# A change to a kernel

A Trainium2 kernel in raw Bass. Each change is traced through the code before it is run; then its result is given, and at the end why.

## The inputs

From the reference program:

~~~python
D_MODEL = 1024
BATCH = 1
SEQ = 512
DEPTH = 2
DEC_BATCH = 8
DEC_SEQ = 1
PAST_LEN = 2048
PAGE_SIZE = 128
N_HEADS = 8
N_KV_HEADS = 2
KV_GROUP = N_HEADS // N_KV_HEADS
ATTN_WIDTH = D_MODEL // 2
HEAD_DIM = ATTN_WIDTH // N_HEADS
ROPE_THETA = 500000.0
N_IDX_HEADS = 8
IDX_DIM = 64
TOPK_MAX = 256
Q_BLOCK = 128
POOL_WINDOWS = (2, 4, 8, 16)
N_POOL_GROUPS = len(POOL_WINDOWS)
POOL_WIDTH = D_MODEL - ATTN_WIDTH
POOL_GROUP_DIM = POOL_WIDTH // N_POOL_GROUPS
POOL_BUF = max(POOL_WINDOWS) - 1
D_FF = 2816
CONV_WIDTH = 3
RMS_EPS = 1e-6
SPLIT_SIZES = (ATTN_WIDTH, N_KV_HEADS * HEAD_DIM, N_KV_HEADS * HEAD_DIM,
               N_IDX_HEADS * IDX_DIM, IDX_DIM, N_IDX_HEADS, POOL_WIDTH)
IN_WIDTH = sum(SPLIT_SIZES)
kernel_name = "hymba_dsa_pool_convffn_step"
_drawn_inputs = setup_inputs
def setup_inputs(seed: int = 0) -> dict:
    key = jax.random.key(seed)
    ks = jax.random.split(key, 24)
    n_pages = PAST_LEN // PAGE_SIZE
    n_phys = (DEC_BATCH * n_pages * 5) // 4
    f32 = jnp.float32
    nrm = lambda k, shape, s=1.0: jax.random.normal(k, shape, f32) * s
    gain = lambda k: 1.0 + 0.05 * jax.random.normal(k, (DEPTH, D_MODEL), f32)
    page_table = jax.random.permutation(ks[7], n_phys)[:DEC_BATCH * n_pages].reshape(DEC_BATCH, n_pages).astype(jnp.int32)
    return {
        'x_prompt': nrm(ks[0], (BATCH, SEQ, D_MODEL)),
        'x_sample': nrm(ks[1], (DEC_BATCH, DEC_SEQ, D_MODEL)),
        'cache_k': nrm(ks[2], (DEPTH, n_phys, PAGE_SIZE, N_KV_HEADS, HEAD_DIM)),
        'cache_v': nrm(ks[3], (DEPTH, n_phys, PAGE_SIZE, N_KV_HEADS, HEAD_DIM)),
        'cache_idx_k': nrm(ks[4], (DEPTH, n_phys, PAGE_SIZE, IDX_DIM)),
        'state_pool': nrm(ks[5], (DEPTH, DEC_BATCH, POOL_BUF, POOL_WIDTH)),
        'state_conv': nrm(ks[6], (DEPTH, DEC_BATCH, CONV_WIDTH - 1, D_FF)),
        'page_table': page_table,
        'g_pre_mix': gain(ks[8]),
        'w_in': nrm(ks[9], (DEPTH, D_MODEL, IN_WIDTH), D_MODEL ** -0.5),
        'w_pool': nrm(ks[10], (DEPTH, N_POOL_GROUPS, POOL_GROUP_DIM, POOL_GROUP_DIM), POOL_GROUP_DIM ** -0.5),
        'pool_scale': 1.0 + 0.1 * nrm(ks[11], (DEPTH, POOL_WIDTH)),
        'w_out': nrm(ks[12], (DEPTH, D_MODEL, D_MODEL), D_MODEL ** -0.5),
        'g_post_mix': gain(ks[13]),
        'g_pre_ffn': gain(ks[14]),
        'w_gate': nrm(ks[15], (DEPTH, D_MODEL, D_FF), D_MODEL ** -0.5),
        'w_val': nrm(ks[16], (DEPTH, D_MODEL, D_FF), D_MODEL ** -0.5),
        'conv_w': nrm(ks[17], (DEPTH, CONV_WIDTH, D_FF), 0.5),
        'conv_b': nrm(ks[18], (DEPTH, D_FF), 0.02),
        'w_down': nrm(ks[19], (DEPTH, D_FF, D_MODEL), D_FF ** -0.5),
        'g_post_ffn': gain(ks[20]),
    }
def setup_inputs(seed=0):
    import zlib
    import numpy as np
    out = dict(_drawn_inputs(seed))
    spreads = {}
    factors = {'conv_b': 2.801}
    for name, (base, spread) in spreads.items():
        noise = np.random.default_rng([zlib.crc32(name.encode()), seed]).standard_normal(out[name].shape)
        drawn = base * np.exp(spread * noise) if base else spread * noise
        out[name] = __import__('jax').numpy.asarray(drawn.astype(out[name].dtype))
    for name, factor in factors.items():
        out[name] = (out[name] * factor).astype(out[name].dtype)
    return out
~~~

## The kernel

This version passes the check below. Parts that the changes do not touch are left out, as marked.

~~~python
from contextlib import ExitStack
import numpy as np
import concourse.bass as bass
from concourse import mybir
F32 = mybir.dt.float32
BF16 = mybir.dt.bfloat16
I32 = mybir.dt.int32
ALU = mybir.AluOpType
ACT = mybir.ActivationFunctionType
AX = mybir.AxisListType
P = 128
D_MODEL, SEQ, DEPTH, NB = 1024, 512, 2, 8
PAST, PAGE = 2048, 128
N_PHYS = 160
N_HEADS, HD = 8, 64
TOPK_P, TOPK_S = 128, 256
WINDOWS = (2, 4, 8, 16)
POOL_BUF = 15
D_FF = 2816
EPS = 1e-6
ROPE_THETA = 500000.0
Q0, K0, V0, QI0, KI0, XP0, IN_WIDTH = 0, 512, 640, 768, 1280, 1352, 1864
KD = D_MODEL // P
NF = D_FF // P
TOK = SEQ + NB
HT = TOK // 2
NT = SEQ // P
NPG = PAST // PAGE
NPP = NPG // 2
KVW = 328
NEG = -3.0e38
TAKEN = -3.3e38
KEYS_BEFORE = {1: 0, 2: 256, 3: 640}
KEYS_ALL = 1152
_CONST = [("ident", P), ("ones", P), ("cosT", TOK), ("sinT", TOK), ("cosN", 40), ("sinN", 40), ("rot", P),
# ... lines 36 to 42 left out
NCONST = _n
def constants():
    c = np.zeros((P, NCONST), np.float32)
    def put(name, a, rows=P):
        lo, hi = CO[name]
        c[:rows, lo:hi] = a
# ... lines 49 to 55 left out
    ct, st, rot = np.ones((P, TOK)), np.zeros((P, TOK)), np.zeros((P, P))
# ... lines 57 to 91 left out
    lo, hi = CO["bits"]
# ... lines 93 to 96 left out
QI_T, XP_T, Q_T, PM_T, WO_T, GV_T = 0, 4, 8, 12, 16, 24
DN_T = GV_T + 2 * NF
TILES = DN_T + KD
EVAC_GATE = 24
EVAC_DN = EVAC_GATE + NF
EVACS = EVAC_DN + KD
C_WO, C_GV = 8, 12
C_DN = C_GV + NF
CHUNKS = C_DN + KD
CHUNK_DMAS = {0: 3, 1: 1, 2: 1, 3: 1, 4: 1, 5: 4, 6: 4, 7: 1, 8: 3, 9: 3, 10: 3, 11: 3}
def dmas_before(c):
    return sum(CHUNK_DMAS.get(i, 2 if i < C_DN else 1) for i in range(c % 2, c + 1, 2))
SLOT_DMAS = (dmas_before(CHUNKS - 2), dmas_before(CHUNKS - 1))
UNITS = NT * N_HEADS
BITS = 31
def build(nc, A, O, scratch):
    ctx = ExitStack()
    class Signal:
        def __init__(self, name, per):
            self.sem, self.per = ctx.enter_context(nc.semaphore(name)), per
        def __call__(self, rnd, n):
            return self.sem, rnd * self.per + n
    class Steps(Signal):
        def begin(self, rnd):
            self.rnd, self.n = rnd, 0
        def add(self, ins):
            ins.then_inc(self.sem, 1)
            self.n += 1
        def last(self):
            return self(self.rnd, self.n)
        def end(self):
            assert self.n == self.per, (self.sem, self.n)
    with ctx:
        def sb(name, shape, dt=F32):
            return ctx.enter_context(nc.sbuf_tensor(name, shape, dt))
        C = sb("C", [P, NCONST])
        def const(name, rows=P):
            lo, hi = CO[name]
            return C[0:rows, lo:hi]
# ... lines 136 to 142 left out
        W = sb("W", [P, 2, NF * P])
        vec_rows = sb("vec_rows", [P, P])
        V = sb("V", [P, P])
# ... lines 146 to 148 left out
        NAT = sb("NAT", [P, 5, KVW])
# ... lines 150 to 152 left out
        WI = sb("WI", [P, 5, 8])
        QQ = sb("QQ", [P, 8 * TOK])
        qiT = QQ[:, 0:4 * TOK].rearrange("p (k t) -> p k t", k=4)
        qT = QQ[:, 4 * TOK:].rearrange("p (k t) -> p k t", k=4)
        conv_rows = QQ[0:16, 0:D_FF]
        QZ = sb("QZ", [P, 2, TOK])
        SQ = sb("SQ", [P, 4, TOK])
        RB = SQ[:, :, 0:SEQ]
        SQ0 = SQ[:, 0, :]
        ix = SQ0[0:16, 0:256].rearrange("p (w b i) -> p w b i", w=2, b=NB)
        ixf = SQ0[0:16, 256:384].rearrange("p (b i) -> p b i", b=NB)
        ixi = SQ0[0:16, 384:512].bitcast(I32).rearrange("p (b i) -> p b i", b=NB)
        sc2 = SQ[:, 1, 0:P]
        pT2 = SQ[:, 1, P:2 * P].rearrange("p (t c) -> p t c", t=2)
        QC = sb("QC", [P, 2, TOK])
        TS = sb("TS", [P, TOK])
        rstd = sb("rstd", [P, TOK])
        SEL = sb("SEL", [P, 3 * KEYS_ALL])
        SCT, WK, NOT = (SEL[:, i * KEYS_ALL:(i + 1) * KEYS_ALL] for i in range(3))
        M8 = sb("M8", [P, 8])
        XPb = sb("XPb", [P, 4, POOL_BUF + SEQ])
        XS = sb("XS", [P, 4, NB])
        G = SEL[:, 0:2 * 522].rearrange("p (a t) -> p a t", a=2)
        CV = SEL[:, 1044:1044 + 2 * TOK].rearrange("p (a t) -> p a t", a=2)
        GE = SEL[:, 2084:2084 + 2 * TOK].rearrange("p (a t) -> p a t", a=2)
        CVO = QQ[32:42, 0:D_FF]
        POUT, POUT2 = QZ[0:15, 0, 0:512], QZ[0:NB, 1, 0:512]
        S, S2, J, J2, SA, PA = (yR[0:64, 6144 + 257 * i:6401 + 257 * i] for i in range(6))
        posI = yR[:, 7686:8070].bitcast(I32).rearrange("p (a c) -> p a c", a=3)
        IK = yR[:, 0:64 * P].rearrange("p (j d) -> p j d", j=64)
        KG = yR[:, 0:16 * P].rearrange("p (j d) -> p j d", j=16)
        VG = yR[:, 2048:4096].rearrange("p (j d) -> p j d", j=16)
        KTS = yR[:, 4096:6144].rearrange("p (j d) -> p j d", j=16)
        DIFF = yR[:, 8192:8192 + 4 * TOK].rearrange("p (g t) -> p g t", g=4)
        OA = yR[:, 8192:9216].bitcast(BF16).rearrange("p (c i) -> p c i", i=16)
        OB = yR[:, 9216:11264].bitcast(BF16).rearrange("p (c w i) -> p c w i", w=2, i=16)
        LA = moR[:, 0:4 * 527].rearrange("p (g t) -> p g t", g=4)
        LB = moR[:, 2108:2108 + 3 * 527].rearrange("p (g t) -> p g t", g=3)
        KIS = moR[:, 0:1024].rearrange("p (a t) -> p a t", a=2)
        SW = moR[:, 1024:2048]
        ARS = moR[:, 0:1024].rearrange("p (a t) -> p a t", a=2)
        ARP = moR[:, 1024:3072].rearrange("p (a t) -> p a t", a=4)
        ART = moR[:, 3072:4096].rearrange("p (a t) -> p a t", a=2)
        att = sb("att", [P, 4, 4])
        PT = sb("PT", [P, NB, NPG], I32)
# ... lines 198 to 210 left out
        IDX = sb("IDX", [P, NB, 2], I32)
# ... lines 212 to 215 left out
        ps = ctx.enter_context(nc.psum_tensor("ps", [P, 8, 512], F32))
        def main(g):
            return ps[:, 2 * (g % 2):2 * (g % 2) + 2, 0:HT]
        def halves(ap):
            return ap.rearrange("p (f t) -> p f t", f=2)
# ... lines 221 to 242 left out
        evac = Signal("evac", EVACS)
# ... lines 244 to 251 left out
        sel_ready = Signal("sel_ready", 3)
# ... lines 253 to 260 left out
        sT_mm = Signal("sT_mm", 2)
        sT_ev = Signal("sT_ev", 1)
# ... lines 263 to 311 left out
        passed = {e.engine: Signal(f"passed{i}", 0) for i, e in
                  enumerate((nc.sync, nc.gpsimd, nc.tensor, nc.scalar, nc.vector))}
        ffn_step = Steps("ffn_step", 4)
        pool_step = Signal("pool_step", 1)
        def gain(a, k):
            return V[:, 8 * a + k:8 * a + k + 1]
        G_PRE_MIX, G_POST_MIX, G_PRE_FFN, G_POST_FFN = range(4)
        def wslot(c):
            return W[:, c % 2, :]
        def pair_w(c):
            return wslot(c)[:, 0:2048].rearrange("p (k n) -> p k n", k=KD)
        x_rows = yR[:, 0:NT * D_MODEL].rearrange("p (t d) -> p t d", t=NT)
        xs_rows = yR[0:NB, 4096:4096 + D_MODEL]
        def wait_alone(eng, sem, value):
            eng.wait_ge(sem, value)
            eng.sem_inc(passed[eng.engine].sem, 1)
        block = ctx.enter_context(nc.Block())
        @block.sync
        def _(sp):
            sp.dma_start(C[:, :], A["consts"]).then_inc(const_in.sem, 16)
            sp.dma_start(PT[:, :, :].rearrange("p b j -> p (b j)"),
                         A["page_table"].rearrange("b j -> (b j)").partition_broadcast(P)).then_inc(const_in.sem, 16)
            sp.dma_start(x_rows, A["x_prompt"][0].rearrange("(t p) d -> p t d", p=P)).then_inc(x_in.sem, 16)
            sp.dma_start(xs_rows, A["x_sample"][:, 0, :]).then_inc(x_in.sem, 16)
            def layer(l):
                w_in = A["w_in"][l].rearrange("(k p) n -> p k n", p=P)
                def load(c):
                    s = w_in_slot[c % 2].sem
                    if c == 0:
                        d = wslot(0)[:, 0:KD * KVW].rearrange("p (k n) -> p k n", k=KD)
                        sp.dma_start(d[:, :, 0:128], w_in[:, :, K0:K0 + 128]).then_inc(s, 16)
                        sp.dma_start(d[:, :, 128:200], w_in[:, :, KI0:KI0 + 72]).then_inc(s, 16)
                        sp.dma_start(d[:, :, 200:328], w_in[:, :, V0:V0 + 128]).then_inc(s, 16)
# ... lines 345 to 418 left out
                def gate_value(i, slot):
                    d = W[:, slot, 0:2048].rearrange("p (a k n) -> p a k n", a=2, k=KD)
                    for a, name in enumerate(("w_gate", "w_val")):
                        sp.dma_start(d[:, a], A[name][l].rearrange("(k p) (i n) -> p k i n", p=P, n=P)[:, :, i, :]
                                     ).then_inc(w_in_slot[slot].sem, 16)
# ... lines 424 to 450 left out
        def _(gp):
# ... lines 452 to 456 left out
            def cos_part(l, j):
                wait_alone(gp, *evac(l, (QI_T if j < 4 else Q_T - 4) + j + 1))
                if j >= 2:
                    wait_alone(gp, *rope_done(l, j - 1))
                nc.gpsimd.tensor_tensor(QC[:, j % 2, :], QZ[:, j % 2, :], const("cosT"), ALU.mult
                                        ).then_inc(qc_ready.sem, 1)
            def add_updates(l, at):
                for k in range(KD):
                    wait_alone(gp, *upd(l, at + k + 1))
                    nc.gpsimd.tensor_tensor(xT[:, k, :], xT[:, k, :], mo[:, k, :], ALU.add
                                            ).then_inc(x_ready.sem, 1)
            def layer(l):
# ... lines 469 to 476 left out
                for j in range(4):
                    cos_part(l, j)
                wait_alone(gp, *evac(l, Q_T))
                wait_alone(gp, *stok_ready(l, 2))
                wait_alone(gp, *sdot_mm(l, 17))
# ... lines 482 to 514 left out
        def _(pe):
# ... lines 516 to 526 left out
            def squares(l, n, k):
                for f in range(2):
                    last = mm(ps[:, 4 + f, 0:HT], ones, SQ[:, k % 4, f * HT:(f + 1) * HT],
                              start=(k == 0), stop=(k == KD - 1))
                last.then_inc(sq_used.sem, 1)
            def arrived(l, c):
                pe.wait_ge(*w_in_slot[c % 2](l, 16 * dmas_before(c)))
            def product(g, lhsT, rhs, nk, extras=None, before=None):
                for k in range(nk):
                    if before:
                        before(k)
                    for f in range(2):
                        last = mm(ps[:, 2 * (g % 2) + f, 0:HT], lhsT(k), rhs[:, k, f * HT:(f + 1) * HT],
                                  start=(k == 0), stop=(k == nk - 1))
                    if extras and k % 2 == 1 and k < nk - 1:
                        extras.pop(0)()
                last.then_inc(tile_done.sem, 1)
                if extras:
                    extras.pop(0)()
            def layer(l):
# ... lines 547 to 561 left out
                for t in range(5):
                    m, bank = (P, t) if t < NT else (NB, 6)
                    pe.wait_ge(*(evac(l, 0) if t < NT else prep_ev(l, 3)))
                    for k in range(KD):
                        if t == 0:
# ... lines 567 to 569 left out
                    last.then_inc(kv_mm.sem, 1)
                def tile8(g, c, u, rhs=hT, **kw):
                    product(g, lambda k: pair_w(c)[:, k, u * P:(u + 1) * P], rhs, KD, **kw)
                def partner(j):
                    pe.wait_ge(*evac(l, (QI_T if j < 4 else Q_T - 4) + j + 1))
                    if j == 0:
                        pe.wait_ge(*kv_ev(l, 5))
                        pe.wait_ge(*kt_ev(l, 4))
                    elif j == 4:
                        pe.wait_ge(*sw_used(l, 8))
                    else:
                        pe.wait_ge(*rot_used(l, j))
                    for f in range(2):
                        last = mm(ps[:, 6 + f, 0:HT], const("rot"), QZ[:, j % 2, f * HT:(f + 1) * HT],
                                  start=True, stop=True)
                    last.then_inc(rot_mm.sem, 1)
                for j in range(4):
                    if j % 2 == 0:
                        arrived(l, 1 + j // 2)
                    pe.wait_ge(*(kv_ev(l, 2 + 2 * j) if j < 2 else evac(l, j - 1)))
                    tile8(QI_T + j, 1 + j // 2, j % 2)
                    if j == 1:
# ... lines 592 to 606 left out
                for d in range(24):
# ... lines 608 to 614 left out
                    mm(ps[:, 4 + d % 2, 0:P * (t + 1)], qiT[rows, h // 2, t * P:(t + 1) * P],
                       kiT[rows, 0:P * (t + 1)], start=True, stop=True).then_inc(dot_mm.sem, 1)
                pe.wait_ge(*rot_used(l, 4))
                mm(ps[:, 6, 0:32], const("swap"), qiT[:, 0:4, SEQ:TOK], start=True, stop=True
                   ).then_inc(qib_mm.sem, 1)
                pe.wait_ge(*wd_ready(l, 1))
                mm(ps[:, 7, 0:64], ones[0:8, :], wdiag[:, :, :].rearrange("p b h -> p (b h)"),
                   start=True, stop=True).then_inc(qib_mm.sem, 1)
                def page_products(g):
                    pe.wait_ge(*pg_ev(l, g + 1))
                    for i in range(4):
                        q = 4 * g + i
                        last = mm(ps[:, 6 + q // 32, 16 * (q % 32):16 * (q % 32) + 16],
                                  KIS[:, g % 2, i * P:(i + 1) * P], qib[:, q // NPP, :], start=True, stop=True)
                    last.then_inc(sdot_mm.sem, 1)
                pe.wait_ge(*pages_in(l, 16 * 64))
                for g in range(16):
                    pe.wait_ge(*(dot_relu(l, 23 + g) if g < 2 else pg_ev(l, g - 1)))
                    for i in range(4):
                        last = turn(ps[:, 4 + g % 2, i * P:(i + 1) * P], IK[:, 4 * g + i, :], ident)
                    last.then_inc(pg_mm.sem, 1)
                    if g == 1:
                        pe.wait_ge(*qib_ev(l, 5))
                    if g >= 1:
                        page_products(g - 1)
                page_products(15)
                mm(ps[0:NB, 4, 0:64], kiT[0:64, SEQ:TOK], qib[0:64, :, 0:8], start=True, stop=True
                   ).then_inc(sdot_mm.sem, 1)
                for j in range(4):
                    if j % 2 == 0:
                        arrived(l, 3 + j // 2)
                    pe.wait_ge(*evac(l, XP_T + j - 1))
                    tile8(XP_T + j, 3 + j // 2, j % 2)
                def scores_turned():
                    wait_alone(pe, *stok_ready(l, 2))
                    for e in range(2):
                        last = turn(ps[0:64, 4, e * P:(e + 1) * P], sTok[:, e:P:2], ident)
                    last.then_inc(sT_mm.sem, 1)
                    mm(ps[0:64, 5, 0:1], const("newrow", 8), snew[:, :], start=True, stop=True
                       ).then_inc(sT_mm.sem, 1)
                def count(s):
                    def go():
                        wait_alone(pe, *cnt_ready(l, s + 1))
                        mm(ps[0:64, 4 + s % 2, 300:301], const("same", 64), (cntB if s % 2 else cntA),
                           start=True, stop=True).then_inc(cnt_mm.sem, 1)
                    return go
                extras = [scores_turned] + [count(s) for s in range(1 + BITS)]
                for j in range(4):
                    if j % 2 == 0:
                        arrived(l, 5 + j // 2)
                    pe.wait_ge(*evac(l, Q_T + j - 1))
                    tile8(Q_T + j, 5 + j // 2, j % 2, extras=extras)
                    if j >= 1:
                        partner(3 + j)
                partner(7)
                pe.wait_ge(*rot_used(l, 8))
                for g in range(4):
                    turn(ps[0:15, 6, g * P:(g + 1) * P], XPb[:, g, 512:527], ident)
                for g in range(4):
                    last = turn(ps[0:NB, 7, g * P:(g + 1) * P], XS[:, g, :], ident)
                last.then_inc(pout_mm.sem, 1)
                arrived(l, 7)
                wp = wslot(7)[:, 0:512].rearrange("p (g d) -> p g d", g=4)
                for g in range(4):
                    pe.wait_ge(*evac(l, PM_T + g - 1))
                    pe.wait_ge(*diff_ready(l, 2 * g + 2))
                    for f in range(2):
                        last = mm(ps[:, 2 * (g % 2) + f, 0:HT], wp[:, g, :], DIFF[:, g, f * HT:(f + 1) * HT],
                                  start=True, stop=True)
                    last.then_inc(tile_done.sem, 1)
                    for _ in range(3):
                        if extras:
                            extras.pop(0)()
                while extras:
                    extras.pop(0)()
                def pick_a():
                    wait_alone(pe, *pick_ready(l, 2))
                    wait_alone(pe, *evac(l, WO_T))
                    mm(ps[0:64, 3, 0:1], const("same", 64), cntA, start=True, stop=True).then_inc(pick_mm.sem, 1)
                    mm(ps[0:64, 3, 1:2], const("below", 64), cntB, start=True, stop=True).then_inc(pick_mm.sem, 1)
                def pick_b():
                    wait_alone(pe, *pick_ready(l, 3))
                    mm(ps[0:64, 3, 2:3], const("below", 64), cntA, start=True, stop=True).then_inc(pick_mm.sem, 1)
                    mm(ps[0:64, 3, 3:4], const("newto", 64), J[:, 256:257], start=True, stop=True
                       ).then_inc(pick_mm.sem, 1)
                def pick_c():
                    wait_alone(pe, *pick_ready(l, 4))
                    for g in range(2):
                        last = turn(ps[:, 3, P + 64 * g:P + 64 * g + 64], S2[:, g * P:(g + 1) * P],
                                    ident[0:64, 0:64])
                    last.then_inc(pos_mm.sem, 1)
                def pick_d():
                    wait_alone(pe, *hot_ready(l, 1))
                    for b in range(NB):
                        for g in range(2):
                            for pp in range(NPP):
                                c = 64 * g + NPP * b + pp
                                last = mm(ps[0:16, 3, 256 + 32 * b:288 + 32 * b], OA[:, c, :],
                                          OB[:, c, :, :].rearrange("p w i -> p (w i)"),
                                          start=(g == 0 and pp == 0), stop=(g == 1 and pp == NPP - 1))
                    last.then_inc(list_mm.sem, 1)
                picks = {1: pick_a, 3: pick_b, 5: pick_c, 9: pick_d}
                def scores(i):
                    t, h = divmod(i, N_HEADS)
                    rows = slice(64 * (h // 4), 64 * (h // 4) + 64)
                    if i == 0:
                        pe.wait_ge(*rope_done(l, 8))
                        pe.wait_ge(*evac(l, WO_T))
                    if i >= 3:
                        pe.wait_ge(*qk_used(l, i - 2))
                    mm(ps[:, i % 3, 0:P * (t + 1)], qT[rows, h % 4, t * P:(t + 1) * P],
                       kT[rows, 0:P * (t + 1)], start=True, stop=True).then_inc(qk_mm.sem, 1)
                def turn_probs(i):
                    t = i // N_HEADS
                    pe.wait_ge(*prob_ready(l, i + 1))
                    if i >= 2:
                        pe.wait_ge(*pt_ev(l, i - 1))
                    for kt in range(t + 1):
                        last = turn(ps[:, 4 + i % 2, kt * P:(kt + 1) * P], ARP[:, i % 4, kt * P:(kt + 1) * P], ident)
                    last.then_inc(pt_mm.sem, 1)
# ... lines 735 to 773 left out
                mm(ps[0:64, 3, 400:408], qb[:, :, :].rearrange("p b h -> p (b h)"), kT[:, SEQ:TOK],
                   start=True, stop=True).then_inc(qs_mm.sem, 1)
                wait_alone(pe, *sp_ready(l, 2))
                for t in range(2):
# ... lines 778 to 792 left out
                for m in range(KD):
                    if m % 2 == 0:
                        arrived(l, C_WO + m // 2)
                    if m >= 2:
                        pe.wait_ge(*evac(l, WO_T + m - 1))
                        squares(l, 1, m - 2)
                    tile8(WO_T + m, C_WO + m // 2, m % 2)
                for k in (6, 7):
                    pe.wait_ge(*evac(l, WO_T + k + 1))
                    squares(l, 1, k)
                for k in range(KD):
                    pe.wait_ge(*sq_ready(l, KD + k + 1))
                    squares(l, 2, k)
                def gate_value(i, r, u, first):
# ... lines 807 to 809 left out
                    def h_there(k):
                        pe.wait_ge(*h_ready(l, KD + k + 1))
                    pe.wait_ge(*evac(l, i + EVAC_GATE))
                    product(0, lambda k: w[:, 0, k, :], hT, KD, before=h_there if first and u == 0 else None)
                    if first and u == 0:
                        pe.wait_ge(*evac(l, GV_T))
                    else:
                        pe.wait_ge(*val_used(l, i))
                    product(1, lambda k: w[:, 1, k, :], hT, KD)
                    pe.wait_ge(*evac(l, i + EVAC_GATE + 1))
                    if not first:
                        pe.wait_ge(*co_ev(l, i - 1))
# ... lines 822 to 827 left out
                for m in range(KD):
                    arrived(l, C_DN + m)
                    if m < 2:
                        pe.wait_ge(*val_used(l, NF))
                        pe.wait_ge(*evac(l, EVAC_DN))
                    else:
                        pe.wait_ge(*evac(l, EVAC_DN + m - 1))
                        squares(l, 3, m - 2)
                    c = C_DN + m
                    product(DN_T + m, lambda k: wslot(c)[:, k * P:(k + 1) * P], yT, NF)
                for k in (6, 7):
                    pe.wait_ge(*evac(l, EVAC_DN + k + 1))
                    squares(l, 3, k)
            with pe.Fori(0, DEPTH) as l:
# ... lines 842 to 853 left out
        def _(act):
            def copy(out, in_):
                return nc.scalar.activation(out, in_, ACT.Copy)
# ... lines 857 to 861 left out
            def roots(l, n):
                for f in range(2):
                    act.wait_ge(*var_ready(l, 2 * n + f + 1))
                    r = rstd[:, f * HT:(f + 1) * HT]
                    nc.scalar.activation(r, r, ACT.Sqrt).then_inc(root_ready.sem, 1)
            def squares_of_x(l, n):
                for k in range(KD):
                    act.wait_ge(*x_ready(l, 4 * n + k + 1))
                    if k >= 4:
                        act.wait_ge(*sq_used(l, KD * n + k - 3))
                    nc.scalar.activation(SQ[:, k % 4, :], xT[:, k, :], ACT.Square).then_inc(sq_ready.sem, 1)
            def output_tile(l, n, g, k):
                act.wait_ge(*tile_done(l, g + 1))
                if k >= 4:
                    act.wait_ge(*sq_used(l, KD * n + k - 3))
                copy(halves(mo[:, k, :]), main(g))
                nc.scalar.activation(halves(SQ[:, k % 4, :]), main(g), ACT.Square).then_inc(evac.sem, 1)
            def layer(l):
                act.wait_ge(*prep_mm(l, 1))
# ... lines 881 to 891 left out
                def q_copy(j, g):
                    act.wait_ge(*tile_done(l, g + 1))
                    if j >= 2:
                        act.wait_ge(*rot_mm(l, j - 1))
                        act.wait_ge(*qc_ready(l, j - 1))
                    copy(halves(QZ[:, j % 2, :]), main(g)).then_inc(evac.sem, 1)
                q_copy(0, QI_T)
                q_copy(1, QI_T + 1)
# ... lines 900 to 920 left out
                heads = "p b (j two) -> p two j b"
                lo, hi = slice(0, 64), slice(64, 128)
                low = q[lo, :, 0:8].rearrange(heads, two=2)
                high = q[hi, :, 8:16].rearrange(heads, two=2)
                swapped = ps[:, 6, 0:32].rearrange("p (j b) -> p j b", j=4)
                copy(low[:, 0], qiT[lo, :, SEQ:TOK]).then_inc(qib_ev.sem, 1)
                copy(low[:, 1], swapped[lo]).then_inc(qib_ev.sem, 1)
                copy(high[:, 1], qiT[hi, :, SEQ:TOK]).then_inc(qib_ev.sem, 1)
                copy(high[:, 0], swapped[hi]).then_inc(qib_ev.sem, 1)
                act.wait_ge(*qib_mm(l, 2))
                copy(wbc[:, :, :].rearrange("p b h -> p (b h)"), ps[:, 7, 0:64]).then_inc(qib_ev.sem, 1)
                for g in range(16):
                    act.wait_ge(*pg_mm(l, g + 1))
                    if g >= 2:
                        act.wait_ge(*sdot_mm(l, g - 1))
                    copy(KIS[:, g % 2, :], ps[:, 4 + g % 2, :]).then_inc(pg_ev.sem, 1)
                for j in range(4):
                    act.wait_ge(*tile_done(l, XP_T + j + 1))
                    X = ps[:, 2 * (j % 2):2 * (j % 2) + 2, :]
                    copy(XPb[:, j, POOL_BUF:POOL_BUF + HT], X[:, 0, 0:HT])
                    copy(XPb[:, j, POOL_BUF + HT:], X[:, 1, 0:SEQ - HT])
                    copy(XS[:, j, :], X[:, 1, SEQ - HT:HT]).then_inc(evac.sem, 1)
                act.wait_ge(*sT_mm(l, 1))
                copy(S[:, 0:256].rearrange("p (r e) -> p e r", e=2),
                     ps[0:64, 4, 0:256].rearrange("p (e r) -> p e r", e=2)).then_inc(sT_ev.sem, 1)
                for j in range(4):
                    q_copy(4 + j, Q_T + j)
                act.wait_ge(*pout_mm(l, 1))
                act.wait_ge(*qc_ready(l, 8))
                copy(POUT[0:15, :], ps[0:15, 6, :])
                copy(POUT2[:, :], ps[0:NB, 7, :]).then_inc(pout_ev.sem, 1)
                for g in range(4):
                    act.wait_ge(*tile_done(l, PM_T + g + 1))
                    nc.scalar.activation(halves(hT[:, 4 + g, :]), main(g), ACT.Copy, scale=V[:, 32 + g:33 + g]
                                         ).then_inc(evac.sem, 1)
                act.wait_ge(*rope_done(l, 8))
                copy(qb[lo, :, 0:4].rearrange("p b j -> p j b"), qT[lo, :, SEQ:TOK]).then_inc(qib_ev.sem, 1)
                copy(qb[hi, :, 4:8].rearrange("p b j -> p j b"), qT[hi, :, SEQ:TOK]).then_inc(qib_ev.sem, 1)
                def exponentials(i):
                    n = P * (1 + i // N_HEADS)
                    act.wait_ge(*neg_max(l, i + 1))
                    if i >= 4:
                        act.wait_ge(*pt_mm(l, i - 3))
                    a = att[:, i % 4, :]
                    nc.scalar.activation(ARP[:, i % 4, 0:n], ARS[:, i % 2, 0:n], ACT.Exp, bias=a[:, 0:1],
                                         accum_out=a[:, 1:2]).then_inc(exp_done.sem, 1)
                def probs_copied(i):
                    n = P * (1 + i // N_HEADS)
                    act.wait_ge(*pt_mm(l, i + 1))
                    if i >= 2:
                        act.wait_ge(*pv_mm(l, i - 1))
                    copy(ART[:, i % 2, 0:n], ps[:, 4 + i % 2, 0:n]).then_inc(pt_ev.sem, 1)
# ... lines 973 to 1009 left out
                def gate_tile(i, u, first):
                    act.wait_ge(*tile_done(l, i * 2 + GV_T + 1))
                    if not first:
                        act.wait_ge(*conv_done(l, i - 1))
                        act.wait_ge(*co_mm(l, i - 1))
                    copy(halves(G[:, u, 2:522]), main(0)).then_inc(evac.sem, 1)
                    act.wait_ge(*conv_done(l, i + 1))
                    if not first:
# ... lines 1018 to 1040 left out
        def _(dve):
# ... lines 1042 to 1054 left out
            def inverse_root(l, n):
                dve.wait_ge(*sq_used(l, KD * (n + 1)))
                for f in range(2):
                    ts(rstd[:, f * HT:(f + 1) * HT], ps[:, 4 + f, 0:HT], 1.0 / D_MODEL, EPS, ALU.mult, ALU.add
                       ).then_inc(var_ready.sem, 1)
                for f in range(2):
                    r = rstd[:, f * HT:(f + 1) * HT]
                    dve.wait_ge(*root_ready(l, 2 * n + f + 1))
                    nc.vector.reciprocal(r, r).then_inc(rstd_ready.sem, 1)
                dve.wait_ge(*rstd_ready(l, 2 * n + 2))
            def normed(l, n, a):
                inverse_root(l, n)
                for k in range(KD):
                    stt(hT[:, k, :], xT[:, k, :], gain(a, k), rstd[:, :], ALU.mult, ALU.mult).then_inc(h_ready.sem, 1)
            def update(l, n, a):
                inverse_root(l, n)
                for k in range(KD):
                    stt(mo[:, k, :], mo[:, k, :], gain(a, k), rstd[:, :], ALU.mult, ALU.mult).then_inc(upd.sem, 1)
            def layer(l):
                st = dve_step
                st.begin(l)
                def then_wait(ins):
                    st.add(ins)
                    wait_alone(dve, *st.last())
                dve.wait_ge(*prep_ev(l, 3))
                normed(l, 0, G_PRE_MIX)
# ... lines 1081 to 1088 left out
                st.add(tt(r4[2], x2, c, ALU.mult))
                then_wait(tt(r4[3], x1, s, ALU.mult))
                tt(x1, r4[0], r4[1], ALU.subtract)
                tt(x2, r4[2], r4[3], ALU.add).then_inc(nat_ready.sem, 1)
                ts(WI[:, :, :], NAT[:, :, 192:200], 8 ** -0.5, None, ALU.mult).then_inc(nat_ready.sem, 1)
                dve.wait_ge(*nat_ready(l, 2))
                tt(wdiag[:, :, :], WI[0:8, 4, :].unsqueeze(1).broadcast_to([8, NB, 8]),
                   ident[0:8, 0:8].unsqueeze(2).broadcast_to([8, NB, 8]), ALU.mult).then_inc(wd_ready.sem, 1)
                def rope(j):
                    dst = qiT[:, j, :] if j < 4 else qT[:, j - 4, :]
                    dve.wait_ge(*rot_mm(l, j + 1))
                    if j:
                        dve.wait_ge(*rope_done(l, j))
                    tt(halves(TS[:, :]), ps[:, 6:8, 0:HT], halves(const("sinT")), ALU.mult).then_inc(rot_used.sem, 1)
                    dve.wait_ge(*rot_used(l, j + 1))
                    dve.wait_ge(*qc_ready(l, j + 1))
                    tt(dst, TS[:, :], QC[:, j % 2, :], ALU.add).then_inc(rope_done.sem, 1)
                for j in range(4):
                    rope(j)
                for d in range(24):
                    t, h = 1 + d // 8, d % 8
                    n = P * (t + 1)
                    sc = SCT[:, KEYS_BEFORE[t]:KEYS_BEFORE[t] + n]
                    dve.wait_ge(*dot_relu(l, d + 1))
                    if h:
                        dve.wait_ge(*dot_acc(l, d))
                    stt(sc, RB[:, d % 4, 0:n], WI[:, t, h:h + 1],
                        sc if h else const("mask")[:, 384 - P * t:384 - P * t + n],
                        ALU.mult, ALU.add).then_inc(dot_acc.sem, 1)
                wait_alone(dve, *dot_acc(l, 24))
                def choose(t, r):
                    lo, n = KEYS_BEFORE[t], P * (t + 1)
                    left = (SCT if r == 0 else WK)[:, lo:lo + n]
                    then_wait(nc.vector.max(M8[:, :], left))
                    then_wait(nc.vector.match_replace(WK[:, lo:lo + n], M8[:, :], left, TAKEN))
                    if r == TOPK_P // 8 - 1:
                        tt(NOT[:, lo:lo + n], WK[:, lo:lo + n], SCT[:, lo:lo + n], ALU.is_ge
                           ).then_inc(sel_ready.sem, 1)
                for t in (1, 2):
                    for r in range(TOPK_P // 8):
                        choose(t, r)
                dve.wait_ge(*sdot_mm(l, 17))
                dve.wait_ge(*qib_ev(l, 5))
                for b in range(NB):
                    stt(SW[:, P * b:P * b + P].rearrange("p (j h) -> p j h", h=8),
                        ps[:, 6 + b // 4, P * (b % 4):P * (b % 4) + P].rearrange("p (j h) -> p j h", h=8), 0.0,
                        wbc[:, b:b + 1, :].broadcast_to([P, 16, 8]), ALU.max, ALU.mult).then_inc(sw_used.sem, 1)
                stt(sdot[:, :], ps[0:8, 4, 0:64], 0.0, wdiag[:, :, :].rearrange("p b h -> p (b h)"),
                    ALU.max, ALU.mult).then_inc(sw_used.sem, 1)
                dve.wait_ge(*sw_used(l, 9))
                nc.vector.tensor_reduce(sTok[:, :], SW.rearrange("p (c h) -> p c h", h=8), AX.X, ALU.add
                                        ).then_inc(stok_ready.sem, 1)
                nc.vector.tensor_reduce(snew[:, :], sdot[:, :], AX.X, ALU.add).then_inc(stok_ready.sem, 1)
                cand = candI[:, 0:1].bitcast(F32)
                thr = cols[:, 7:8]
                def count(s):
                    src, by = (S, 0.0) if s == 0 else (S2, cand)
                    ts(J[:, :], src[:, :], by, None, ALU.is_ge, ALU.add, accum_out=(cntB if s % 2 else cntA)
                       ).then_inc(cnt_ready.sem, 1)
                def counted(s):
                    return ps[0:64, 4 + s % 2, 300:301]
                def bits_start():
                    dve.wait_ge(*sT_ev(l, 1))
                    dve.wait_ge(*sT_mm(l, 2))
                    then_wait(tt(S[:, 256:257], ps[0:64, 5, 0:1], const("newneg", 64), ALU.add))
                    count(0)
                def bits_sign():
                    dve.wait_ge(*cnt_mm(l, 1))
                    then_wait(ts(cols[:, 8:9], counted(0), float(TOPK_S), -2.0, ALU.is_lt, ALU.mult))
                    st.add(ts(sgn, cols[:, 8:9], 1.0, None, ALU.add))
                    then_wait(ts(kth, cols[:, 8:9], -(PAST + 1 - 2 * TOPK_S + 1) / 2.0, float(TOPK_S),
                                 ALU.mult, ALU.add))
                    st.add(ts(S2[:, 0:256], S[:, 0:256], sgn, None, ALU.mult))
                    st.add(stt(S2[:, 256:257], ps[0:64, 5, 0:1], sgn, const("newneg", 64), ALU.mult, ALU.add))
                    then_wait(nc.vector.tensor_copy(candI[:, 0:1], const("bits", 64).bitcast(I32)[:, 30:31]))
                    count(1)
                def bit(s):
                    b = BITS - s
                    bits = const("bits", 64).bitcast(I32)
                    dve.wait_ge(*cnt_mm(l, s + 1))
                    then_wait(ts(candI[:, 1:2], counted(s), kth, float(1 << b), ALU.is_lt, ALU.mult))
                    if b:
                        then_wait(stt(candI[:, 0:1], candI[:, 1:2], bits[:, b - 1:b], candI[:, 0:1],
                                      ALU.bitwise_or, ALU.bitwise_xor))
                        count(s + 1)
                    else:
                        then_wait(tt(candI[:, 0:1], candI[:, 1:2], candI[:, 0:1], ALU.bitwise_xor))
                        then_wait(tt(thr, cand, sgn, ALU.mult))
                steps = [bits_start, bits_sign] + [lambda s=s: bit(s) for s in range(1, BITS + 1)]
                def pooled(g):
                    w = WINDOWS[g]
                    res = (LA[:, 0], LB[:, 0], LA[:, 2], LB[:, 2])[g]
                    edge = const("edge")[:, POOL_BUF * g:POOL_BUF * (g + 1)]
                    if g == 0:
                        dve.wait_ge(*sums_ready(l, 4))
                        dve.wait_ge(*evac(l, Q_T))
                    then_wait(tt(res[:, 15:30], res[:, 15:30], edge, ALU.mult))
                    stt(DIFF[:, g, 0:SEQ], res[:, 15:527], 1.0 / w, XPb[:, g, 15:527], ALU.mult, ALU.subtract
                        ).then_inc(diff_ready.sem, 1)
                    stt(DIFF[:, g, SEQ:TOK], XS[:, g, :], 1.0 / w - 1.0, prevs[:, 8 * g:8 * g + 8],
                        ALU.mult, ALU.add).then_inc(diff_ready.sem, 1)
                for r in range(TOPK_P // 8):
                    choose(3, r)
                    for _ in range(2):
                        if steps:
                            steps.pop(0)()
                    for j in {4: (4,), 6: (5,), 7: (6, 7)}.get(r, ()):
                        rope(j)
                    if r == 7:
                        for g in range(4):
                            pooled(g)
                while steps:
                    steps.pop(0)()
                def pick_a():
                    ts(J[:, :], S[:, :], thr, None, ALU.is_gt, ALU.add, accum_out=cntA).then_inc(pick_ready.sem, 1)
                    ts(J2[:, :], S[:, :], thr, None, ALU.is_equal, ALU.add, accum_out=cntB
                       ).then_inc(pick_ready.sem, 1)
                def pick_b():
                    dve.wait_ge(*pick_mm(l, 2))
                    dve.wait_ge(*pick_ready(l, 2))
                    st.add(ts(need, ps[0:64, 3, 0:1], -1.0, float(TOPK_S), ALU.mult, ALU.add))
                    then_wait(nc.vector.tensor_copy(offs, ps[0:64, 3, 1:2]))
                    then_wait(nc.vector.tensor_tensor_scan(S2[:, :], J2[:, :], J2[:, :], offs, ALU.add, ALU.bypass))
                    then_wait(stt(S2[:, :], S2[:, :], need, J2[:, :], ALU.is_le, ALU.mult))
                    then_wait(tt(J[:, :], J[:, :], S2[:, :], ALU.add))
                    ts(J2[:, 0:256], J[:, 0:256], 1.0, None, ALU.mult, ALU.add, accum_out=cntA
                       ).then_inc(pick_ready.sem, 1)
                def pick_c():
                    dve.wait_ge(*pick_mm(l, 4))
                    st.add(nc.vector.tensor_copy(snegc, ps[0:64, 3, 3:4]))
                    then_wait(nc.vector.tensor_copy(offs, ps[0:64, 3, 2:3]))
                    then_wait(nc.vector.tensor_tensor_scan(S2[:, 0:256], J[:, 0:256], J[:, 0:256], offs,
                                                           ALU.add, ALU.bypass))
                    tt(S2[:, 0:256], S2[:, 0:256], J[:, 0:256], ALU.mult).then_inc(pick_ready.sem, 1)
                def pick_d():
                    dve.wait_ge(*pos_mm(l, 1))
                    then_wait(ts(posI[:, 0, :], ps[:, 3, P:2 * P], -1.0, None, ALU.add))
                    st.add(ts(posI[:, 1, :], posI[:, 0, :], 4, None, ALU.arith_shift_right))
                    then_wait(ts(posI[:, 2, :], posI[:, 0, :], 15, None, ALU.bitwise_and))
                    iota = const("iota16").unsqueeze(1).broadcast_to([P, P, 16])
                    def wide(ap):
                        return ap.unsqueeze(2).broadcast_to([P, P, 16])
                    st.add(tt(OA[:, :, :], wide(posI[:, 1, :]), iota, ALU.is_equal))
                    then_wait(tt(OB[:, :, 1, :], wide(posI[:, 2, :]), iota, ALU.is_equal))
                    then_wait(tt(OB[:, :, 0, :], OB[:, :, 1, :], wide(phys[:, :, :, :].rearrange("p g b j -> p (g b j)")),
                                 ALU.mult))
                    ts(OB[:, :, 1, :], OB[:, :, 1, :], const("tok"), None, ALU.mult).then_inc(hot_ready.sem, 1)
                def pick_e():
                    dve.wait_ge(*list_ev(l, 1))
                    then_wait(stt(ixf[:, :, :], ix[:, 0], float(PAGE), ix[:, 1], ALU.mult, ALU.add))
                    ts(ixi[:, :, :], ixf[:, :, :], base[0:16, :], None, ALU.add).then_inc(list_ready.sem, 1)
                picks = {0: pick_a, 2: pick_b, 4: pick_c, 6: pick_d, 14: pick_e}
                def masked(i):
# ... lines 1242 to 1255 left out
                def normalised(i):
                    n = P * (1 + i // N_HEADS)
                    dve.wait_ge(*exp_done(l, i + 1))
                    then_wait(nc.vector.reciprocal(att[:, i % 4, 2:3], att[:, i % 4, 1:2]))
                    ts(ARP[:, i % 4, 0:n], ARP[:, i % 4, 0:n], att[:, i % 4, 2:3], None, ALU.mult
                       ).then_inc(prob_ready.sem, 1)
                dve.wait_ge(*sel_ready(l, 3))
                for i in range(UNITS + 1):
                    if i < UNITS:
# ... lines 1265 to 1270 left out
                dve.wait_ge(*qs_ev(l, 2))
                then_wait(tt(tmp8[:, :], ps[0:64, 3, 400:408], const("diag", 64), ALU.mult))
                then_wait(nc.vector.tensor_reduce(SA[:, 256:257], tmp8[:, :], AX.X, ALU.add))
                then_wait(ts(cols[:, 9:10], snegc, -NEG, NEG, ALU.mult, ALU.add))
                st.add(tt(SA[:, 256:257], SA[:, 256:257], cols[:, 9:10], ALU.add))
                then_wait(stt(SA[:, 255:256], snegc, NEG, SA[:, 255:256], ALU.mult, ALU.add))
                nc.vector.tensor_reduce(sm[:, 0:1], SA[:, :], AX.X, ALU.max, negate=True).then_inc(ss_ready.sem, 1)
                dve.wait_ge(*se_ready(l, 1))
                then_wait(nc.vector.reciprocal(sm[:, 2:3], sm[:, 1:2]))
                ts(PA[:, :], PA[:, :], sm[:, 2:3], None, ALU.mult).then_inc(sp_ready.sem, 1)
                dve.wait_ge(*sp_ready(l, 1))
                ts(pnd[:, :], const("diag", 64), PA[:, 256:257], None, ALU.mult).then_inc(sp_ready.sem, 1)
                st.add(ts(base[:, :], base[:, :], float(N_PHYS * PAGE), None, ALU.add))
                update(l, 1, G_POST_MIX)
# ... lines 1285 to 1289 left out
                def conv_tile(i, u, rnd, first):
# ... lines 1291 to 1297 left out
                    g, cv = G[:, u, :], CV[:, u, :]
                    dve.wait_ge(*evac(l, i + (EVAC_GATE + 1)))
                    if not first:
                        dve.wait_ge(*gelu_done(l, i - 1))
# ... lines 1302 to 1322 left out
_SHAPES = {
# ... lines 1324 to 1331 left out
def kernel(**inputs):
# ... lines 1333 to 1337 left out
    A = {n[3:]: nc.dram_tensor(n, a.shape, mybir.dt.from_np(a.dtype), kind="ExternalInput").ap()
         for n, a in arrays.items()}
    O = {n: nc.dram_tensor(f"out_{n}", s, F32, kind="ExternalOutput").ap() for n, s in _SHAPES.items()}
    scratch = nc.dram_tensor("slot_lists", (NB, TOPK_S), I32, kind="Internal").ap()
# ... lines 1342 to 1345 left out
~~~

## The check

Each version is built for the chip and then run in the instruction-level simulator with its race detector on. The run must end, and the outputs must be finite and agree with the reference within bounds. A version can fail by a data race, a semaphore race, a deadlock, NaN or inf, wrong values, a read of memory that it has not written, or a refusal by the build. The simulator fills memory that was never written with NaN and refuses most reads of bytes that still belong to an earlier tile.

## Change 1, to the kernel above

~~~diff
--- before.py
+++ after.py
@@ -169,7 +169,7 @@
         rstd = sb("rstd", [P, TOK])
         SEL = sb("SEL", [P, 3 * KEYS_ALL])
         SCT, WK, NOT = (SEL[:, i * KEYS_ALL:(i + 1) * KEYS_ALL] for i in range(3))
-        M8 = sb("M8", [P, 8])
+        M8 = sb("M8", [P, 2, 8])
         XPb = sb("XPb", [P, 4, POOL_BUF + SEQ])
         XS = sb("XS", [P, 4, NB])
         G = SEL[:, 0:2 * 522].rearrange("p (a t) -> p a t", a=2)
@@ -326,6 +326,7 @@
             eng.wait_ge(sem, value)
             eng.sem_inc(passed[eng.engine].sem, 1)
         block = ctx.enter_context(nc.Block())
+        nc.disable_value_cache = True
         @block.sync
         def _(sp):
             sp.dma_start(C[:, :], A["consts"]).then_inc(const_in.sem, 16)
@@ -640,11 +641,6 @@
                 page_products(15)
                 mm(ps[0:NB, 4, 0:64], kiT[0:64, SEQ:TOK], qib[0:64, :, 0:8], start=True, stop=True
                    ).then_inc(sdot_mm.sem, 1)
-                for j in range(4):
-                    if j % 2 == 0:
-                        arrived(l, 3 + j // 2)
-                    pe.wait_ge(*evac(l, XP_T + j - 1))
-                    tile8(XP_T + j, 3 + j // 2, j % 2)
                 def scores_turned():
                     wait_alone(pe, *stok_ready(l, 2))
                     for e in range(2):
@@ -661,12 +657,19 @@
                 extras = [scores_turned] + [count(s) for s in range(1 + BITS)]
                 for j in range(4):
                     if j % 2 == 0:
+                        arrived(l, 3 + j // 2)
+                    pe.wait_ge(*evac(l, XP_T + j - 1))
+                    tile8(XP_T + j, 3 + j // 2, j % 2, extras=extras)
+                for j in range(4):
+                    if j % 2 == 0:
                         arrived(l, 5 + j // 2)
                     pe.wait_ge(*evac(l, Q_T + j - 1))
                     tile8(Q_T + j, 5 + j // 2, j % 2, extras=extras)
                     if j >= 1:
                         partner(3 + j)
                 partner(7)
+                for step in extras:
+                    step()
                 pe.wait_ge(*rot_used(l, 8))
                 for g in range(4):
                     turn(ps[0:15, 6, g * P:(g + 1) * P], XPb[:, g, 512:527], ident)
@@ -682,11 +685,6 @@
                         last = mm(ps[:, 2 * (g % 2) + f, 0:HT], wp[:, g, :], DIFF[:, g, f * HT:(f + 1) * HT],
                                   start=True, stop=True)
                     last.then_inc(tile_done.sem, 1)
-                    for _ in range(3):
-                        if extras:
-                            extras.pop(0)()
-                while extras:
-                    extras.pop(0)()
                 def pick_a():
                     wait_alone(pe, *pick_ready(l, 2))
                     wait_alone(pe, *evac(l, WO_T))
@@ -934,15 +932,15 @@
                     if g >= 2:
                         act.wait_ge(*sdot_mm(l, g - 1))
                     copy(KIS[:, g % 2, :], ps[:, 4 + g % 2, :]).then_inc(pg_ev.sem, 1)
+                act.wait_ge(*sT_mm(l, 1))
+                copy(S[:, 0:256].rearrange("p (r e) -> p e r", e=2),
+                     ps[0:64, 4, 0:256].rearrange("p (e r) -> p e r", e=2)).then_inc(sT_ev.sem, 1)
                 for j in range(4):
                     act.wait_ge(*tile_done(l, XP_T + j + 1))
                     X = ps[:, 2 * (j % 2):2 * (j % 2) + 2, :]
                     copy(XPb[:, j, POOL_BUF:POOL_BUF + HT], X[:, 0, 0:HT])
                     copy(XPb[:, j, POOL_BUF + HT:], X[:, 1, 0:SEQ - HT])
                     copy(XS[:, j, :], X[:, 1, SEQ - HT:HT]).then_inc(evac.sem, 1)
-                act.wait_ge(*sT_mm(l, 1))
-                copy(S[:, 0:256].rearrange("p (r e) -> p e r", e=2),
-                     ps[0:64, 4, 0:256].rearrange("p (e r) -> p e r", e=2)).then_inc(sT_ev.sem, 1)
                 for j in range(4):
                     q_copy(4 + j, Q_T + j)
                 act.wait_ge(*pout_mm(l, 1))
@@ -1116,17 +1114,32 @@
                         sc if h else const("mask")[:, 384 - P * t:384 - P * t + n],
                         ALU.mult, ALU.add).then_inc(dot_acc.sem, 1)
                 wait_alone(dve, *dot_acc(l, 24))
-                def choose(t, r):
+                def best(t, r):
                     lo, n = KEYS_BEFORE[t], P * (t + 1)
                     left = (SCT if r == 0 else WK)[:, lo:lo + n]
-                    then_wait(nc.vector.max(M8[:, :], left))
-                    then_wait(nc.vector.match_replace(WK[:, lo:lo + n], M8[:, :], left, TAKEN))
-                    if r == TOPK_P // 8 - 1:
-                        tt(NOT[:, lo:lo + n], WK[:, lo:lo + n], SCT[:, lo:lo + n], ALU.is_ge
-                           ).then_inc(sel_ready.sem, 1)
-                for t in (1, 2):
-                    for r in range(TOPK_P // 8):
-                        choose(t, r)
+                    st.add(nc.vector.max(M8[:, t % 2, :], left))
+                    return st.last()
+                def taken(t, r):
+                    lo, n = KEYS_BEFORE[t], P * (t + 1)
+                    left = (SCT if r == 0 else WK)[:, lo:lo + n]
+                    st.add(nc.vector.match_replace(WK[:, lo:lo + n], M8[:, t % 2, :], left, TAKEN))
+                    return st.last()
+                def chosen(t):
+                    lo, n = KEYS_BEFORE[t], P * (t + 1)
+                    tt(NOT[:, lo:lo + n], WK[:, lo:lo + n], SCT[:, lo:lo + n], ALU.is_ge
+                       ).then_inc(sel_ready.sem, 1)
+                found, left = [None, None], [None, None]
+                for r in range(TOPK_P // 8):
+                    for i, t in enumerate((1, 2)):
+                        if left[i]:
+                            wait_alone(dve, *left[i])
+                        found[i] = best(t, r)
+                    for i, t in enumerate((1, 2)):
+                        wait_alone(dve, *found[i])
+                        left[i] = taken(t, r)
+                for i, t in enumerate((1, 2)):
+                    wait_alone(dve, *left[i])
+                    chosen(t)
                 dve.wait_ge(*sdot_mm(l, 17))
                 dve.wait_ge(*qib_ev(l, 5))
                 for b in range(NB):
@@ -1188,15 +1201,19 @@
                     stt(DIFF[:, g, SEQ:TOK], XS[:, g, :], 1.0 / w - 1.0, prevs[:, 8 * g:8 * g + 8],
                         ALU.mult, ALU.add).then_inc(diff_ready.sem, 1)
                 for r in range(TOPK_P // 8):
-                    choose(3, r)
-                    for _ in range(2):
-                        if steps:
-                            steps.pop(0)()
-                    for j in {4: (4,), 6: (5,), 7: (6, 7)}.get(r, ()):
+                    if r:
+                        wait_alone(dve, *left)
+                    found = best(3, r)
+                    steps.pop(0)()
+                    wait_alone(dve, *found)
+                    left = taken(3, r)
+                    steps.pop(0)()
+                    for j in {11: (4,), 13: (5,), 15: (6, 7)}.get(r, ()):
                         rope(j)
-                    if r == 7:
-                        for g in range(4):
-                            pooled(g)
+                    if 11 <= r < 15:
+                        pooled(r - 11)
+                wait_alone(dve, *left)
+                chosen(3)
                 while steps:
                     steps.pop(0)()
                 def pick_a():
~~~

### Trace

1. Hunks in order.
- `M8` grows from `[P, 8]` to `[P, 2, 8]`.
- `nc.disable_value_cache = True` is set once, before the engine bodies.
- PE: the XP tile loop moves below the definition of `extras` and receives `extras`.
- PE: leftovers run after `partner(7)`. The pops between PM tiles go.
- ACT: the copy of scores into `S` (bank 4, `sT_mm`, `sT_ev`) moves ahead of the XP evacuations.
- DVE: `choose` splits into `best`, `taken` and `chosen`. t=1 and t=2 interleave over `M8[:, t % 2]`, `WK`, `dve_step`.
- DVE, t=3: one step runs between `best` and `taken`, one after. Ropes move to r=11, 13, 15 and `pooled` to r=11..14.

2. `M8`: t=1 and t=3 take slot 1, t=2 takes slot 0. Each slice is `[P, 8]`, the shape used before. Growth is 32 bytes per partition, so no sum is needed.

3. Value cache. `found` and `left` hold `(sem, rnd * per + n)` from `st.last()`, used some instructions later. The switch affects how the builder computes such values. The Trainium skill does not say whether it exists or what it costs in registers. This stays a small unknown.

4. Does `dve_step` still total its constant? Before, three groups of 16 rounds with two additions each gave 96. Now `best` and `taken` add one each, again 96. `chosen` increments only `sel_ready`, three times as before. The steps are unchanged, so the total does not move.

5. Interleave, r=0. `best(1,0)` gives n+1 and `best(2,0)` n+2. The wait for n+1 precedes `taken(1,0)` (n+3), the wait for n+2 precedes `taken(2,0)` (n+4). r=1: the wait for n+3 precedes `best(1,1)`, which reads WK 0:256 and overwrites M8 slot 1, both settled by that wait. The wait for n+4 precedes `best(2,1)`. r=15 ends with waits for both `left` values before `chosen(1)` and `chosen(2)`. Can the wait for n+1 be met by another increment? All come from VectorE, whose queue is strict FIFO according to the Trainium skill's PSUM page, so the first increment is that of `best(1)`. A read after write on VectorE still needs a wait or an explicit drain, and each one here has its wait.

6. t=3. r=0 skips the `left` wait. `best(3,0)` reads SCT, settled by `wait_alone(dve, *dot_acc(l, 24))`, and reuses slot 1 after `taken(1,15)` was waited for. `taken(3,r)` follows `wait_alone(dve, *found)`. `best(3,r+1)` follows `wait_alone(dve, *left)`. The steps touch S, S2, J and cols, not WK or M8. The last `left` is waited for before `chosen(3)`. The name `left` inside the helpers is local, and the outer one is a tuple by r=1.

7. Counts. `steps` has 2+31 = 33 entries; 32 unconditional pops are legal, and `bit(31)` remains for the `while`. `extras` has 33 entries. `product` with nk=8 pops after k=1, 3, 5 and once after the tile: four per tile, 32 over eight tiles. The final `for step in extras` runs `count(31)`. `cnt_mm` reaches 32, as before.

8. First trips, is there a cycle? During XP tile 0, k=1, `scores_turned` waits for `stok_ready` 2, which DVE reaches after t=1,2 and `sdot_mm` 17; PE signalled 17 before the tile. ACT then copies S, having waited only for `sT_mm` 1, and no longer needs XP tiles first. At k=3 `count(0)` needs `cnt_ready` 1 from `bits_start`, which needs `sT_ev` 1 and `sT_mm` 2, both already issued without `tile_done`. Had the ACT copy stayed behind XP, this would hang; its move closes that. After the tile `count(2)` needs step 2 at r=1, free of any rope.

9. Middle trip. Step k produces `cnt_ready` k+1 and waits for `cnt_mm` k; `count(s)` is extra s+1. Through Q tile 1 (sixth tile) extras 0..23 run, ending with `count(22)`. DVE at r=11 has popped steps 0..23; step 23 waits for `cnt_mm` 23, delivered by `count(22)`. Then `rope(4)` waits for `rot_mm` 5 from `partner(4)`, issued right after that tile. It needs `evac` 9 and `sw_used` 8, both available. Does PE need DVE beyond `rope(4)` first? `count(22)` needs only step 22. No cycle.

10. Late trips. Q tile 2 runs `count(23)`..`count(26)`; DVE at r=12,13 runs steps 24..27, the last waiting for `cnt_mm` 27. `partner(5)` waits for `rot_used` 5, given at r=11; `rope(5)` at r=13 meets it. Q tile 3 waits for `evac` 10: `q_copy(5)` needs `rot_mm` 4 and `qc_ready` 4, already passed. It runs `count(27)`..`count(30)`; step 31 at r=15 waits for `cnt_mm` 31. `partner(6)` needs `evac` 11 and `rot_used` 6. `rope(6)` then frees `partner(7)`, whose `evac` 12 needs `rot_mm` 6 and `qc_ready` 6. `rope(7)` takes `rot_mm` 8. `count(31)` needs `cnt_ready` 32 from step 31, before `rope(6)`. `bit(31)` finishes.

11. `pooled` now runs between ropes. It waits for `sums_ready` 4 and `evac` 8; part of the GpSimd body is left out. Formerly all ropes preceded `pooled` in DVE order, and `rope(7)` needs `qc_ready` 8, so no cosine product could depend on `diff_ready`. Similarly `pooled(0)` now follows `rope(4)`; sums held behind a later rope would stall it. The printed front of GpSimd waits for `evac` 8, `stok_ready` 2 and `sdot_mm` 17 ahead of its remaining work, but the place of the sums relative to `cos_part(4..7)` is left out. If they came after `cos_part(6)`, which waits for `rope_done` 5, then `pooled(0)` would wait for a sum that needs a rope at r=13. Those opening waits match the sums' inputs and LA's overlay on KIS, which points to sums first.

12. PSUM banks 4 and 5. `scores_turned` overwrites bank 4 after `stok_ready` 2, hence after DVE's read of `ps[0:8, 4, 0:64]`. `count(0)` writes bank 4 only after `cnt_ready` 1, which follows `sT_ev`, so ACT's copy has ended. `count(1)` writes bank 5 after `bits_sign` read column 0 of it and waited. Bank 4/5 then alternate with DVE reading one before the next count there. XP and Q groups accumulate in banks 0..3, and `start=True` clears bits only in its own 2 KiB bank, so open groups survive the inserted products.

13. SBUF overlays. S lies in yR 6144:6401, inside IK. ACT writes it after `sT_mm` 1; PE completes in order, so every IK transpose has read. S2 and J follow from that. DIFF starts at 8192, past IK. PM tiles keep `diff_ready(2g+2)`. LA overlays KIS, whose last reader precedes `sdot_mm` 17. `partner` writes banks 6 and 7 under the same `rot_used` waits; POUT's transposes still wait for `rot_used` 8.

14. PM and the picks. PM tile 0 waits for `evac` 11, tile 1 for `evac` 12. Removing pops there leaves nothing unserved, since all extras have run by then. `pick_a` still waits for `evac(WO_T)`.

15. Weighing: no fault follows from the printed lines. The riskiest new access is ACT's early write to S with bank 4, closed by `act.wait_ge(*sT_mm(l, 1))` and by `bits_start` waiting for `sT_ev`; the riskiest schedule is ropes against counts, which matches at r=11, 13 and 15. Residual doubt is the cache switch and the unseen GpSimd order. The forecast is a pass.

Verdict before the run: it passes the check (chance of passing: 84 in 100).

### Result

The version passed the check.

## Why change 1 passed

A near version deadlocked:

~~~text
DeadlockException: Deadlock detected!
simulate(): machine quiescent with 8 timeline(s) still parked — deadlock:
  Core 0: ACT waits for PE, PE waits for DVE, DVE waits for ACT.
  The program has branches, so an instruction said to be still to come may never run.
  Core 0: ACT is stuck at I-3805 (Activation, kernel.py:853): tile_done (Sem122) is 4 and must be >= 5. PE I-1176 (Matmult, kernel.py:539) adds 1 on each pass of its loop, and PE is stuck in that loop at I-1603; 39 more instructions would add to it.
[cut]
~~~

From that version to this one:

~~~diff
--- before.py
+++ after.py
@@ -327,4 +327,5 @@
             eng.sem_inc(passed[eng.engine].sem, 1)
         block = ctx.enter_context(nc.Block())
+        nc.disable_value_cache = True
         @block.sync
         def _(sp):
@@ -932,4 +933,7 @@
                         act.wait_ge(*sdot_mm(l, g - 1))
                     copy(KIS[:, g % 2, :], ps[:, 4 + g % 2, :]).then_inc(pg_ev.sem, 1)
+                act.wait_ge(*sT_mm(l, 1))
+                copy(S[:, 0:256].rearrange("p (r e) -> p e r", e=2),
+                     ps[0:64, 4, 0:256].rearrange("p (e r) -> p e r", e=2)).then_inc(sT_ev.sem, 1)
                 for j in range(4):
                     act.wait_ge(*tile_done(l, XP_T + j + 1))
@@ -938,7 +942,4 @@
                     copy(XPb[:, j, POOL_BUF + HT:], X[:, 1, 0:SEQ - HT])
                     copy(XS[:, j, :], X[:, 1, SEQ - HT:HT]).then_inc(evac.sem, 1)
-                act.wait_ge(*sT_mm(l, 1))
-                copy(S[:, 0:256].rearrange("p (r e) -> p e r", e=2),
-                     ps[0:64, 4, 0:256].rearrange("p (e r) -> p e r", e=2)).then_inc(sT_ev.sem, 1)
                 for j in range(4):
                     q_copy(4 + j, Q_T + j)
@@ -1126,7 +1127,6 @@
                 def chosen(t):
                     lo, n = KEYS_BEFORE[t], P * (t + 1)
-                    if True:
-                        tt(NOT[:, lo:lo + n], WK[:, lo:lo + n], SCT[:, lo:lo + n], ALU.is_ge
-                           ).then_inc(sel_ready.sem, 1)
+                    tt(NOT[:, lo:lo + n], WK[:, lo:lo + n], SCT[:, lo:lo + n], ALU.is_ge
+                       ).then_inc(sel_ready.sem, 1)
                 found, left = [None, None], [None, None]
                 for r in range(TOPK_P // 8):
~~~

The weak point is the first XP tile. `tile8(XP_T + j, 3 + j // 2, j % 2, extras=extras)` puts waits inside a product whose `tile_done` comes only after its last matmul. At k=1 `scores_turned` runs; at k=3 `count(0)` waits for `cnt_ready` 1. DVE gives that in `bits_start`, after `dve.wait_ge(*sT_ev(l, 1))`. ACT gives `sT_ev` with the copy into `S`.

In this version that copy stands before the XP evacuations and needs only `act.wait_ge(*sT_mm(l, 1))`, which the tile's first extra has signalled. The loop therefore stays open.

The near version had the copy after those evacuations. ACT then stopped at `act.wait_ge(*tile_done(l, XP_T + j + 1))`, at j=0 a wait for 5. The message shows exactly this: `tile_done` is 4 and must be >= 5, and ACT waits for PE, PE for DVE, DVE for ACT. The part printed names no semaphore for PE or DVE; they are likely `cnt_ready` 1 and `sT_ev` 1.

The kernel before the change kept the copy there safely, because its XP tiles carried no extras.

The rule comes from the code: a wait inside a product must not depend on that product's own completion. The cache switch and the removed `if True:` are likely unrelated to the deadlock.

The trace in hindsight. The forecast was right. Step 8 decided it: it named the cycle and the move that opens it, and the near version's message confirms both.

Step 11 is false in "cos_part(6), which waits for `rope_done` 5, then `pooled(0)` would wait for a sum that needs a rope at r=13". `rope_done` 5 comes from `rope(4)`, at r=11 and before `pooled(0)`; `rope(5)` at r=13 gives 6, which `cos_part(7)` awaits.

The recounts of 96 additions, 33 steps, 33 extras, four pops per tile and the waits at r=11, 13 and 15 hold.

Step 3 rested on an unknown about the cache and step 11 on left-out GpSimd lines. The pass settles both for the checker; no chip run is shown.

To carry over. When work that waits on another engine is moved inside a matmul group, follow each wait back through every engine's program order and check that none passes through an evacuation that awaits the same group's completion signal. Recount which loop trip supplies each semaphore value.
